# A change to a kernel

A Trainium2 kernel in raw Bass. Each change is traced through the code before it is run; then its result is given, and at the end why.

## The inputs

From the reference program:

~~~python
D_MODEL = 1024
BATCH = 1
SEQ = 2048
DEPTH = 1
MEM_LEN = 256
GLA_HEADS = 4
GLA_DK = D_MODEL // 16
GLA_DV = D_MODEL // 8
GLA_KW = GLA_HEADS * GLA_DK
GLA_WIDTH = GLA_HEADS * GLA_DV
GLA_GATE_RANK = 16
GLA_TAU = 16.0
GLA_CHUNK = 64
CONV_CH = D_MODEL // 4
CONV_WIDTH = 3
XA_HEADS = 4
XA_DH = D_MODEL // 16
XA_WIDTH = XA_HEADS * XA_DH
MIX_WIDTH = GLA_WIDTH + CONV_CH + XA_WIDTH
IN_SIZES = (GLA_KW, GLA_KW, GLA_WIDTH, GLA_WIDTH, GLA_GATE_RANK,
            CONV_CH, CONV_CH, CONV_CH, XA_WIDTH)
IN_COLS = sum(IN_SIZES)
D_FF = 4 * D_MODEL
LN_EPS = 1e-5
RMS_EPS = 1e-6
kernel_name = "hybrid_gla_shortconv_memxattn_deepnorm"
_drawn_inputs = setup_inputs
def setup_inputs(seed: int = 0) -> dict:
    key = jax.random.key(seed)
    ks = jax.random.split(key, 20)
    f32 = jnp.float32
    beta = (8.0 * DEPTH) ** -0.25
    def nrm(k, shape, scale):
        return jax.random.normal(k, shape, f32) * scale
    L = DEPTH
    return {
        "x": jax.random.normal(ks[0], (BATCH, SEQ, D_MODEL), f32),
        "mem": jax.random.normal(ks[1], (BATCH, MEM_LEN, D_MODEL), f32),
        "w_in": nrm(ks[2], (L, D_MODEL, IN_COLS), D_MODEL ** -0.5),
        "w_gate_up": nrm(ks[3], (L, GLA_GATE_RANK, GLA_KW), GLA_GATE_RANK ** -0.5),
        "b_gate": nrm(ks[4], (L, GLA_KW), 0.1),
        "conv_w": nrm(ks[5], (L, CONV_WIDTH, CONV_CH), CONV_WIDTH ** -0.5),
        "gla_norm_g": 1.0 + nrm(ks[6], (L, GLA_DV), 0.02),
        "w_mem_kv": nrm(ks[7], (L, D_MODEL, 2 * XA_WIDTH), D_MODEL ** -0.5),
        "w_out": nrm(ks[8], (L, MIX_WIDTH, D_MODEL), beta * MIX_WIDTH ** -0.5),
        "ln1_g": 1.0 + nrm(ks[9], (L, D_MODEL), 0.02),
        "ln1_b": nrm(ks[10], (L, D_MODEL), 0.02),
        "w_ff1": nrm(ks[11], (L, D_MODEL, D_FF), D_MODEL ** -0.5),
        "w_ff2": nrm(ks[12], (L, D_FF, D_MODEL), beta * D_FF ** -0.5),
        "ln2_g": 1.0 + nrm(ks[13], (L, D_MODEL), 0.02),
        "ln2_b": nrm(ks[14], (L, D_MODEL), 0.02),
    }
def setup_inputs(seed=0):
    import zlib
    import numpy as np
    out = dict(_drawn_inputs(seed))
    spreads = {}
    factors = {'b_gate': 6.1,
     'gla_norm_g': 22.899,
     'ln1_g': 2.734,
     'ln1_b': 2.766,
     'ln2_g': 7.522,
     'ln2_b': 7.883,
     'mem': 3.957,
     'w_mem_kv': 3.886}
    for name, (base, spread) in spreads.items():
        noise = np.random.default_rng([zlib.crc32(name.encode()), seed]).standard_normal(out[name].shape)
        drawn = base * np.exp(spread * noise) if base else spread * noise
        out[name] = __import__('jax').numpy.asarray(drawn.astype(out[name].dtype))
    for name, factor in factors.items():
        out[name] = (out[name] * factor).astype(out[name].dtype)
    return out
~~~

## The kernel

This version passes the check below. Parts that the changes do not touch are left out, as marked.

~~~python
from contextlib import ExitStack
import concourse.bass as bass
from concourse import mybir
F32 = mybir.dt.float32
F32R = mybir.dt.float32r
U8 = mybir.dt.uint8
ALU = mybir.AluOpType
ACT = mybir.ActivationFunctionType
AX_X = mybir.AxisListType.X
P = 128
BLK = 512
CH = 128
NCH = BLK // CH
LEVELS = [1, 2, 4, 8, 16, 32, 64]
DK, DV, HEADS = 64, 128, 4
# ... lines 16 to 25 left out
OB_XA, OB_GLA, OB_USES = 0, 4, 12
AUX_LOW, AUX_GATE, AUX_GLA, AUX_PAIR, AUX_USES = 0, 1, 3, 7, 17
# ... lines 28 to 41 left out
def hybrid_layer(nc, x, mem, w_in, w_gate_up, b_gate, conv_w, gla_norm_g, w_mem_kv, w_out,
                 ln1_g, ln1_b, w_ff1, w_ff2, ln2_g, ln2_b, normed, out):
    S, D = x.shape[1], x.shape[2]
# ... lines 45 to 72 left out
    with ExitStack() as ctx:
        def sb(name, shape, dt=F32):
            return ctx.enter_context(nc.sbuf_tensor(name, shape, dt))
        def sem(name):
            return ctx.enter_context(nc.semaphore(name))
# ... lines 78 to 96 left out
        with ExitStack() as expand:
            def expand_sb(name, shape, dt=F32):
                return expand.enter_context(nc.sbuf_tensor(name, shape, dt))
# ... lines 100 to 109 left out
            with ExitStack() as late:
                ff.x_hi = late.enter_context(nc.sbuf_tensor("x_hi", [P, 4, 7, 512], F32R))
                ff.x_lo = late.enter_context(nc.sbuf_tensor("x_lo", [P, 4, 7, 512], F32R))
            with ExitStack() as early:
                early.enter_context(nc.sbuf_tensor("x_hi_first", [P, 3, 7, 512], F32R))
                x_ops2 = early.enter_context(nc.sbuf_tensor("x_ops2", [P, 1792], F32))
                early.enter_context(nc.sbuf_tensor("x_hi_rest", [P, 1792], F32))
                early.enter_context(nc.sbuf_tensor("x_lo_first", [P, 3, 7, 512], F32R))
                early.enter_context(nc.sbuf_tensor("x_lo_part", [P, 1560], F32))
                x_piece2 = early.enter_context(nc.sbuf_tensor("x_piece2", [P, 1024], F32))
            ff.w_raw = [raw[:, 0, :], raw[:, 1, :], w_b12[:, :], w_b22[:, :]]
            ff.x_piece_of = [x_piece, x_piece2]
            ff.x_ops_of = [ff.x_ops, x_ops2]
        with ExitStack() as contract:
            def contract_sb(name, shape, dt=F32):
                return contract.enter_context(nc.sbuf_tensor(name, shape, dt))
            contract_sb("expand_part", [P, 12288 + 3072])
            ff.acc = [contract_sb("acc0", [P, NT, D]), contract_sb("acc1", [P, NT, D])]
            ff.g1_row = contract_sb("g1_row", [P, D])
            ff.b1_row = contract_sb("b1_row", [P, D])
            ff.g2_row = contract_sb("g2_row", [P, D])
            ff.b2_row = contract_sb("b2_row", [P, D])
        rows = sb("rows", [P, 4, D])
        y_hi = sb("y_hi", [P, KT, BLK], F32R)
        y_lo = sb("y_lo", [P, KT, BLK], F32R)
        xT_hi = sb("xT_hi", [P, KT, BLK], F32R)
        xT_lo = sb("xT_lo", [P, KT, BLK], F32R)
        qT = sb("qT", [P, 2, BLK])
        kT = sb("kT", [P, 2, BLK])
        v_rows = sb("v_rows", [P, NCH, HEADS * DV])
        xqT = sb("xqT", [P, 2, BLK])
        u = sb("u", [P, 2, BLK + 2])
        gate = sb("gate", [P, 2, BLK])
        k_dec = sb("k_dec", [P, BLK])
        b_last = sb("b_last", [P, 2, NCH])
        decay_last = sb("decay_last", [P, 2, NCH])
        k_lev = sb("k_lev", [P, 5, BLK])
# ... lines 147 to 153 stand in the diff
        y_raw = sb("y_raw", [P, 2, BLK])
        xy_raw = sb("xy_raw", [P, 2, BLK])
        xp = sb("xp", [P, 4, M])
        xpT = sb("xpT", [P, 2, 4 * P])
        k_dec_rows = xp[:, 0:2, :].rearrange("p a (b n) -> p (a b) n", n=P)
        probs = xpT[:, 0, 0:2 * CH]
        mkT = sb("mkT", [P, 2, M])
        mv = sb("mv", [P, 2, 256])
        masks = sb("masks", [P, 6, 2 * 64], U8)
        low = sb("low", [P, KT, 2 * RANK], F32R)
        w_gate = sb("w_gate", [2 * RANK, 256])
        xmax, xnmax, xsum, xrec = (few[:, 4 * i:4 * i + 4] for i in range(4))
        taps = few[:, 16:22].rearrange("p (c w) -> p c w", c=2)
        gate_bias = few[:, 22:24]
        rms_g = few[:, 26:27]
        eps_rms = few[:, 27:28]
        lowT = y_raw[0:2 * RANK, 1, :]
        low_raw = gin[:, 0, 0:KT * RANK].rearrange("p (k n) -> p k n", k=KT)
        mask_f = gin[:, 1, 0:384].rearrange("p (l n) -> p l n", l=6)
        main_banks = ctx.enter_context(nc.psum_tensor("main", [P, RING, 512], F32))
# ... lines 174 to 181 stand in the diff
        main_free = [sem(f"main_free{i}") for i in range(RING)]
        sc_done = [sem(f"sc_done{i}") for i in range(2)]
        sc_free = [sem(f"sc_free{i}") for i in range(2)]
        ob_done, ob_free = sem("ob_done"), sem("ob_free")
        aux_done, aux_free = sem("aux_done"), sem("aux_free")
        x_landed = [sem(f"x_landed{i}") for i in range(4)]
        res_landed = [sem(f"res_landed{i}") for i in range(4)]
        stored = [sem(f"stored{i}") for i in range(4)]
        mem_landed = [sem(f"mem_landed{i}") for i in range(2)]
        small_landed, const_done, const_step = sem("small_landed"), sem("const_done"), sem("const_step")
        xt_hi_done = sem("xt_hi_done")
        low_hi_done, low_split = sem("low_hi_done"), sem("low_split")
        ln_stats, ln_rstd, ln_out = sem("ln_stats"), sem("ln_rstd"), sem("ln_out")
        soft_ready = sem("soft_ready")
        expo_ready, exp_ready, prep_ready = sem("expo_ready"), sem("exp_ready"), sem("prep_ready")
        sq_ready, rms_ready, on_ready = sem("sq_ready"), sem("rms_ready"), sem("on_ready")
        gin_ready, yraw_ready, yhi_ready, y_ready = sem("gin_ready"), sem("yraw_ready"), sem("yhi_ready"), sem("y_ready")
        xmax_ready, xp_ready = sem("xmax_ready"), sem("xp_ready")
        act_step, dve_step = sem("act_step"), sem("dve_step")
        ff.banks, ff.main_banks, ff.sc_banks = [sc[0], sc[1], ob, aux], main_banks, sc_banks
        ff.main, ff.xg_banks = main, [[sc[0], sc[1]], [ob, aux]]
        ff.col_landed = sem("col_landed")
        ff.x_piece_landed = [sem(f"x_piece_landed{i}") for i in range(2)]
        ff.xg_done, ff.x_evac, ff.x_sum = sem("xg_done"), sem("x_evac"), sem("x_sum")
        ff.x_hi_done, ff.x_lo_done = sem("x_hi_done"), sem("x_lo_done")
        ff.w1_landed = [sem(f"w1_landed{i}") for i in range(4)]
        ff.w_sum, ff.slot_used = sem("w_sum"), sem("slot_used")
        ff.sem, ff.raw, ff.w_hi, ff.w_lo, ff.ident, ff.eps_ln = sem, raw, w_hi, w_lo, ident, eps_ln
        ff.hi_done, ff.lo_done, ff.row_used = hi_done, lo_done, row_used
        ff.main_free, ff.main_done, ff.stored = main_free, main_done, stored
        ff.first_slot = 28 * NBLK + 4
        ff.h_dram = nc.dram_tensor("h_dram", (2, 7, 16, P, 512), F32, kind="Internal").ap()
        ff.t_dram = nc.dram_tensor("t_dram", (4, 16, P, 512), F32, kind="Internal").ap()
        ff.xop_dram = nc.dram_tensor("xop_dram", (P, 4, 7, 512), F32, kind="Internal").ap()
        block = ctx.enter_context(nc.Block())
        def mixer_blocks_over(eng):
# ... lines 218 to 221 left out
            eng.wait_ge(aux_done, AUX_USES * NBLK)
# ... lines 223 to 376 left out
        def _(pe):
# ... lines 378 to 399 left out
            def row_piece(t, j0, i, c, a_hi, a_lo, kt0):
# ... lines 401 to 407 left out
                tok = slice(P * c, P * c + P)
                for k in range(2):
                    ins = three(main[c][:, :], a_hi[:, kt0 + k, tok], a_lo[:, kt0 + k, tok], hi[:, k, :],
# ... lines 411 to 419 left out
            def aux_turn(t, use):
                pe.wait_ge(aux_free, AUX_USES * t + use)
            def transpose_k(t, hp):
                pe.wait_ge(prep_ready, 2 * t + hp + 1)
                aux_turn(t, AUX_GLA + AUX_PAIR * hp)
                for c in range(NCH):
                    ins = pe.transpose(aux[:, P * c:P * c + P], k_dec[:, CH * c:CH * c + CH], ident[:, :])
                ins.then_inc(aux_done, 1)
            def score(t, hp, c):
                tok = slice(CH * c, CH * c + CH)
                if c == 0:
                    pe.wait_ge(prep_ready, 2 * t + hp + 1)
                for e in range(2):
                    pe.wait_ge(sc_free[e], SC_USES * t + 2 + SC_GLA + 4 * hp + c)
                for l in range(7):
                    if l == 0:
                        k_side = kT[:, hp, tok]
                    elif l < 6:
                        k_side = k_lev[:, l - 1, tok]
                    else:
                        k_side = k_top[:, c, :]
                    for part in range(2 if l < 6 else 1):
                        keys = slice(64 * part, 64 * part + 64)
                        for e in range(2):
                            head = slice(64 * e, 64 * e + 64)
                            ins = pe.matmul(sc[e][keys, 64 * l:64 * l + 64], k_side[head, keys],
                                            q_lev[head, l, 64 * c:64 * c + 64], start=True, stop=True)
                for part in range(2):
                    keys = slice(64 * part, 64 * part + 64)
                    for e in range(2):
                        head = slice(64 * e, 64 * e + 64)
                        ins = pe.matmul(sc[e][keys, 448:449], gate[head, hp, CH * c + 64 * part:CH * c + 64 * part + 64],
                                        ones[head, 0:1], start=True, stop=True)
                        if part == 1:
                            ins.then_inc(sc_done[e], 1)
            def attend(t, hp, c):
                tok = slice(CH * c, CH * c + CH)
                for e in range(2):
                    pe.wait_ge(sc_free[e], SC_USES * t + 2 + SC_GLA + 4 * hp + c + 1)
                pe.wait_ge(ob_free, OB_USES * t + OB_GLA + 4 * hp + c)
                aux_turn(t, AUX_GLA + AUX_PAIR * hp + 1 + c)
                if hp == 0:
# ... lines 462 to 473 stand in the diff
                aux_turn(t, AUX_GLA + AUX_PAIR * hp + 5 + e)
                pe.wait_ge(sq_ready, 4 * t + 2 * hp + e + 1)
                pe.matmul(aux[:, :], ones[:, :], rr[:, e, :], start=True, stop=True).then_inc(aux_done, 1)
            def xattn_score(t, j):
                if j == 0:
                    for i in range(2):
                        pe.wait_ge(main_free[i], turn(t, J_XQ) + 1)
                for e in range(2):
                    pe.wait_ge(sc_free[e], SC_USES * t + 2 + SC_XA + 2 * j)
                for i in range(2):
                    for e in range(2):
                        ins = pe.matmul(sc[e][:, M * i:M * i + M], xqT[64 * e:64 * e + 64, i, P * j:P * j + P],
                                        mkT[64 * e:64 * e + 64, i, :], start=True, stop=True)
                        if i == 1:
                            ins.then_inc(sc_done[e], 1)
            def xattn_transpose(t, j):
                pe.wait_ge(xp_ready, 4 * t + j + 1)
                for m in range(2):
                    pe.wait_ge(sc_free[m], SC_USES * t + 2 + SC_XA + 2 * j + 1)
                    for h in range(4):
                        ins = pe.transpose(sc[m][:, P * h:P * h + P], xp[:, h, P * m:P * m + P], ident[:, :])
                    ins.then_inc(sc_done[m], 1)
            def xattn_attend(t, j):
                pe.wait_ge(sc_free[0], SC_USES * t + 2 + SC_XA + 2 * j + 2)
                pe.wait_ge(sc_free[1], SC_USES * t + 2 + SC_XA + 2 * j + 2)
                pe.wait_ge(ob_free, OB_USES * t + OB_XA + j)
                for i in range(2):
                    for m in range(2):
                        for e in range(2):
                            ins = pe.matmul(ob[64 * e:64 * e + 64, P * i:P * i + P],
                                            mv[:, m, P * i + 64 * e:P * i + 64 * e + 64],
                                            xpT[:, m, P * (2 * i + e):P * (2 * i + e) + P],
                                            start=(m == 0), stop=(m == 1))
                ins.then_inc(ob_done, 1)
            def mixer_block(t, with_out):
# ... lines 509 to 519 left out
                for k in range(KT):
                    pe.matmul(aux[0:2 * RANK, :], low[:, k, :], xT_lo[:, k, :], start=k == 0, stop=False)
                    ins = pe.matmul(aux[0:2 * RANK, :], low[:, k, :], xT_hi[:, k, :], start=False, stop=k == KT - 1)
                ins.then_inc(aux_done, 1)
                for i in range(2):
                    column_tile(t, J_XQ + i)
                    aux_turn(t, AUX_GATE + i)
                    pe.matmul(aux[:, :], w_gate[:, P * i:P * i + P], lowT, start=True, stop=True
                              ).then_inc(aux_done, 1)
# ... lines 529 to 563 left out
                for c in range(1, NCH):
# ... lines 565 to 572 left out
                for c in range(NCH):
# ... lines 574 to 596 left out
            for i in range(2):
                pe.wait_ge(lo_done, 3 + i)
                for m in range(2):
                    for k in range(4):
                        tok = slice(P * m, P * m + P)
                        ins = three(main[2 + m][:, 0:256], xT_hi[:, 4 * i + k, tok], xT_lo[:, 4 * i + k, tok],
# ... lines 603 to 613 left out
            pe.wait_ge(ob_free, OB_USES * NBLK)
            pe.wait_ge(aux_free, AUX_USES * NBLK)
# ... lines 616 to 638 left out
        def _(act):
            def split(t, j):
                act.wait_ge(raw_landed[j % RAW], 16 * (raw_turn(t, j) + 1))
                reuse(act, t, j)
                act.activation(w_hi[:, j % RING, :], raw[:, j % RAW, :], ACT.Copy).then_inc(hi_done, 1)
# ... lines 644 to 647 left out
            def xT_part(n, uses, b, j):
                act.wait_ge(sc_done[b], uses + 1)
                act.activation(xT_hi[:, 4 * b:4 * b + 4, P * j:P * j + P],
                               sc[b][:, :].rearrange("p (k n) -> p k n", k=4), ACT.Copy).then_inc(xt_hi_done, 1)
# ... lines 652 to 654 left out
                    return
                if i in (2, 5):
                    j = J_H0 if i == 2 else J_H1
                    act.wait_ge(main_free[j % 4], turn(t, j) + 1)
                else:
                    act.wait_ge(yraw_ready, 6 * t + {0: -1, 1: 0, 3: 2, 4: 3}[i])
            def y_part(t, i):
                if i < 2:
                    if not (isinstance(t, int) and t == 0):
                        tile_done(t, J_OUT_B + 3)
                    src = xy_raw[:, i, :]
                    act.wait_ge(ob_free, OB_USES * t + OB_XA + 4)
                else:
                    act.wait_ge(yraw_ready, 6 * t + i - 2 + 1)
                    src = y_raw[:, i % 2, :]
                act.activation(y_hi[:, Y_TILE[i], :], src, ACT.Copy).then_inc(yhi_ready, 1)
            def gate_copy(t, h, steps):
                act.wait_ge(aux_done, AUX_USES * t + AUX_GATE + h + 1)
                act.activation(gate[:, h, :], aux[:, :], ACT.Identity, bias=gate_bias[:, h:h + 1]
                               ).then_inc(aux_free, 1)
                act.wait_ge(aux_free, AUX_USES * t + AUX_GATE + h + 1)
                act.wait_ge(on_ready, 4 * t)
                steps.mark(act.activation(rr[:, h, :], gate[:, h, :], ACT.Abs))
                steps.settle()
                steps.mark(act.activation(rr[:, h, :], rr[:, h, :], ACT.Exp, scale=-1.0))
                steps.settle()
                act.activation(rr[:, h, :], rr[:, h, :], ACT.Ln, bias=ones[:, 0:1]).then_inc(soft_ready, 1)
            def exponentials_q(t, hp):
                act.wait_ge(expo_ready, 4 * t + 2 * hp + 1)
                act.activation(q_lev[:, :, :], q_lev[:, :, :], ACT.Exp, scale=1.0 / TAU).then_inc(exp_ready, 1)
            def exponentials_k(t, hp):
                act.wait_ge(expo_ready, 4 * t + 2 * hp + 2)
                for l in range(1, 6):
                    view = level_view(k_lev[:, l - 1, :], LEVELS[l])[:, :, 0:LEVELS[l]]
                    act.activation(view, view, ACT.Exp, scale=1.0 / TAU)
# ... lines 690 to 696 stand in the diff
                act.wait_ge(aux_done, AUX_USES * t + AUX_GLA + AUX_PAIR * hp + 1)
# ... lines 698 to 708 stand in the diff
                for e in range(2):
                    act.activation(rr[:, e, :], oT[:, e, :], ACT.Square).then_inc(sq_ready, 1)
            def inverse_rms(t, hp, e):
                use = AUX_USES * t + AUX_GLA + AUX_PAIR * hp + 5 + e
                act.wait_ge(aux_done, use + 1)
                act.activation(rr[:, e, :], aux[:, :], ACT.Ln, scale=1.0 / DV, bias=eps_rms[:, :]).then_inc(aux_free, 1)
                act.wait_ge(aux_free, use + 1)
                act.activation(rr[:, e, :], rr[:, e, :], ACT.Exp, scale=-0.5).then_inc(rms_ready, 1)
            def sigmoid(t, g, steps):
                tile_done(t, GATE_TILE[g])
                use = (1, 2, 4, 5)[g]
                gate_in(t, use)
                buf = gin[:, use % 2, :]
                steps.mark(act.activation(buf, main[GATE_TILE[g] % 4][:, :], ACT.Exp, scale=-1.0))
                steps.settle()
                steps.mark(act.activation(buf, buf, ACT.Ln, bias=ones[:, 0:1]))
                steps.settle()
                act.activation(buf, buf, ACT.Exp, scale=-1.0).then_inc(gin_ready, 1)
            def conv_c(t, ch):
                j = (J_C0, J_C1)[ch]
                tile_done(t, j)
                gate_in(t, 3 * ch)
                act.activation(gin[:, ch, :], main[j % 4][:, :], ACT.Copy).then_inc(main_free[j % 4], 1)
            def copy_tile(t, j, dst, scale=1.0):
                tile_done(t, j)
                act.activation(dst, main[j % 4][:, :], ACT.Copy, scale=scale).then_inc(main_free[j % 4], 1)
            def normalise(t, c, steps):
                act.wait_ge(ln_stats, 4 * (t - 1) + c + 1)
                steps.mark(act.activation(rstd[:, c:c + 1], mvar[:, c, 1:2], ACT.Ln, bias=eps_ln[:, :]))
                steps.settle()
                steps.mark(act.activation(rstd[:, c:c + 1], rstd[:, c:c + 1], ACT.Exp, scale=-0.5))
                steps.settle()
                steps.mark(act.activation(nmean[:, c:c + 1], nmean[:, c:c + 1], ACT.Copy, scale=rstd[:, c:c + 1]))
                steps.settle()
                act.activation(rows[:, c, :], rows[:, c, :], ACT.Identity, scale=rstd[:, c:c + 1],
                               bias=nmean[:, c:c + 1]).then_inc(ln_out, 1)
            def mixer_block(t, with_out, steps):
                for j in range(4):
                    for b in range(2):
                        xT_part(8 * t + 4 + 2 * j + b, SC_USES * t + 2 + SC_XT + j, b, j)
                    if with_out and j > 0:
                        next_split(t, J_OUT_A + j - 1)
                    elif not with_out and j in (1, 2):
                        split(0, J_Q + j - 1)
                if with_out:
                    next_split(t, J_OUT_A + 3)
                act.wait_ge(aux_done, AUX_USES * t + AUX_LOW + 1)
                act.wait_ge(y_ready, 8 * t)
                act.activation(lowT, aux[0:2 * RANK, :], ACT.Copy).then_inc(aux_free, 1)
                for i in range(2):
                    copy_tile(t, J_XQ + i, xqT[:, i, :], DK ** -0.5)
                    gate_copy(t, i, steps)
                    next_split(t, J_XQ + i)
                copy_tile(t, J_Q, qT[:, 0, :], DK ** -0.5)
                next_split(t, J_Q)
                for j in range(4):
                    act.wait_ge(xmax_ready, 4 * t + j + 1)
                    for e in range(2):
                        act.wait_ge(sc_done[e], SC_USES * t + 2 + SC_XA + 2 * j + 1)
                        for i in range(2):
                            ins = act.activation(xp[:, 2 * i + e, :], sc[e][:, M * i:M * i + M], ACT.Exp,
                                                 bias=xnmax[:, 2 * e + i:2 * e + i + 1],
                                                 accum_out=xsum[:, 2 * i + e:2 * i + e + 1])
                        ins.then_inc(sc_free[e], 1)
                    act.wait_ge(sc_done[0], SC_USES * t + 2 + SC_XA + 2 * j + 2)
                    act.activation(xpT[:, 0, :], sc[0][:, :], ACT.Copy).then_inc(sc_free[0], 1)
                    if j == 0:
                        copy_tile(t, J_Q + 1, qT[:, 1, :], DK ** -0.5)
                        next_split(t, J_Q + 1)
                    elif with_out:
                        next_split(t, J_OUT_B + j - 1)
                    elif j >= 2:
                        copy_tile(t, J_K + j - 2, kT[:, j - 2, :])
                        next_split(t, J_K + j - 2)
# ... lines 783 to 789 stand in the diff
                    next_split(t, J_OUT_B + 3)
                    copy_tile(t, J_K, kT[:, 0, :])
                    next_split(t, J_K)
                y_part(t, 0)
                y_part(t, 1)
                if with_out:
                    copy_tile(t, J_K + 1, kT[:, 1, :])
                    next_split(t, J_K + 1)
                conv_c(t, 0)
                next_split(t, J_C0)
                next_split(t, J_H0)
                if with_out:
                    for c in range(4):
                        normalise(t, c, steps)
                copy_k_dec(t, 0)
                for i in range(3):
                    next_split(t, J_V + i)
                for i in range(4):
                    copy_tile(t, J_V + i, v_rows[:, i, :])
                next_split(t, J_V + 3)
                copy_o(t, 0, 0)
                copy_o(t, 0, 1)
                next_split(t, J_B0)
                copy_o(t, 0, 2)
                sigmoid(t, 0, steps)
                exponentials_q(t, 1)
                copy_o(t, 0, 3)
                square(t, 0)
                exponentials_k(t, 1)
                next_split(t, J_G0)
                inverse_rms(t, 0, 0)
                sigmoid(t, 1, steps)
                next_split(t, J_G1)
                y_part(t, 2)
                inverse_rms(t, 0, 1)
# ... lines 825 to 854 left out
            act.activation(low[:, :, 0:RANK], low_raw, ACT.Copy).then_inc(low_hi_done, 1)
            for i in range(4):
                act.wait_ge(main_done, i + 1)
                if i < 2:
                    act.activation(mkT[:, i, :], main[i][:, 0:M], ACT.Copy).then_inc(main_free[i], 1)
                    split(0, 4 + i)
                else:
                    act.activation(mv[:, i - 2, :], main[i][:, 0:256], ACT.Copy).then_inc(main_free[i], 1)
# ... lines 863 to 901 left out
        def _(dve):
# ... lines 903 to 910 left out
            def xT_part(n, b, j):
                dve.wait_ge(xt_hi_done, n + 1)
                dst = (slice(None), slice(4 * b, 4 * b + 4), slice(P * j, P * j + P))
                dve.tensor_tensor(xT_lo[dst], sc[b][:, :].rearrange("p (k n) -> p k n", k=4), xT_hi[dst].bitcast(F32),
                                  ALU.subtract).then_inc(sc_free[b], 1)
            def log_decays(t, hp, steps):
# ... lines 917 to 920 left out
                for c in range(NCH):
                    steps.mark(dve.tensor_tensor_scan(gate[:, hp, CH * c:CH * c + CH], ones[:, :],
                                                      gate[:, hp, CH * c:CH * c + CH], 0.0, ALU.mult, ALU.add))
                steps.settle()
                steps.mark(dve.tensor_copy(b_last[:, hp, :], gate[:, hp, CH - 1:BLK:CH]))
# ... lines 926 to 936 left out
            def exponents_k(t, hp):
# ... lines 938 to 942 left out
                dve.tensor_tensor(k_dec[:, :].rearrange("p (c w) -> p c w", w=CH),
                                  b_last[:, hp, :].unsqueeze(2).to_broadcast([P, NCH, CH]),
                                  gate[:, hp, :].rearrange("p (c w) -> p c w", w=CH), ALU.subtract
                                  ).then_inc(expo_ready, 1)
            def decayed(t, hp):
                for j in (J_Q + hp, J_K + hp):
                    dve.wait_ge(main_free[j % 4], turn(t, j) + 1)
                dve.wait_ge(exp_ready, 4 * t + 2 * hp + 1)
                for l, s in enumerate(LEVELS):
                    dst = q_lev[:, l, :].rearrange("p (n w) -> p n w", w=s)
                    dve.tensor_tensor(dst, dst, level_view(qT[:, hp, :], s)[:, :, s:2 * s], ALU.mult)
                dve.wait_ge(exp_ready, 4 * t + 2 * hp + 2)
                dve.tensor_tensor(gate[:, hp, :], qT[:, hp, :], kT[:, hp, :], ALU.mult)
                for l, s in enumerate(LEVELS[1:], 1):
                    dve.tensor_tensor(k_side(l), k_side(l), level_view(kT[:, hp, :], s)[:, :, 0:s], ALU.mult)
                dve.tensor_tensor(q_dec[:, :], q_dec[:, :], qT[:, hp, :], ALU.mult)
                dve.tensor_tensor(k_dec[:, :], k_dec[:, :], kT[:, hp, :], ALU.mult).then_inc(prep_ready, 1)
            def mask_scores(t, hp, c, steps):
                use = SC_USES * t + 2 + SC_GLA + 4 * hp + c + 1
                if isinstance(t, int) and t == 0 and hp == 0 and c == 0:
                    dve.wait_ge(const_done, 3)
                for e in range(2):
                    dve.wait_ge(sc_done[e], use)
                    steps.mark(dve.tensor_scalar(probs[:, CH * e:CH * e + CH], ident[:, :], sc[e][:, 448:449],
                                                 None, ALU.mult))
                steps.settle()
                steps.mark(dve.tensor_copy(level_view(probs[0:64, :], 64)[:, :, 64:128], sc_banks[0:64, :, 384:448]))
                for l, s in enumerate(LEVELS[:6]):
                    steps.settle()
                    dve.nop(nofuse=True)
                    dst = probs.rearrange("p (e n w) -> p e n w", e=2, w=2 * s)[:, :, :, s:2 * s]
                    mask = masks[:, l, :].rearrange("p (e n w) -> p e n w", e=2, w=s)
                    src = sc_banks[:, :, 64 * l:64 * l + 64].rearrange("p e (n w) -> p e n w", w=s)
                    if l < 5:
                        steps.mark(dve.copy_predicated(dst, mask, src))
                        continue
                    for e in range(2):
# ... lines 980 to 991 stand in the diff
                    dve.scalar_tensor_tensor(out=oT[:, e, :], in0=oT[:, e, :], scalar=rms_g[:, 0:1], in1=rr[:, e, :],
                                             op0=ALU.mult, op1=ALU.mult).then_inc(on_ready, 1)
            def silu(t, g):
                j, use = GATE_TILE[g], (1, 2, 4, 5)[g]
                buf = gin[:, use % 2, :]
                dve.wait_ge(gin_ready, 4 * t + g + 1)
                dve.tensor_tensor(buf, buf, main[j % 4][:, :], ALU.mult).then_inc(main_free[j % 4], 1)
            def y_place(t, i):
                dve.wait_ge(y_ready, 8 * t + max(i - 1, 2))
            def gated(t, g):
                j, use, i = GATE_TILE[g], (1, 2, 4, 5)[g], (3, 4, 6, 7)[g]
                dve.wait_ge(on_ready, 4 * t + g + 1)
                dve.wait_ge(main_free[j % 4], turn(t, j) + 1)
                y_place(t, i)
                dve.tensor_tensor(y_raw[:, i % 2, :], oT[:, g % 2, :], gin[:, use % 2, :], ALU.mult
                                  ).then_inc(yraw_ready, 1)
            def conv_input(t, ch, j, steps):
                steps.mark(dve.tensor_copy(u[:, ch, 0:2], u[:, ch, BLK:BLK + 2]))
                steps.settle()
                tile_done(t, j)
                c_tile = J_C0 if ch == 0 else J_C1
                dve.wait_ge(main_free[c_tile % 4], turn(t, c_tile) + 1)
                dve.tensor_tensor(u[:, ch, 2:BLK + 2], gin[:, ch, :], main[j % 4][:, :], ALU.mult
                                  ).then_inc(main_free[j % 4], 1)
            def conv(t, ch, j, steps):
                acc = y_raw[:, ch, :]
                h_tile = J_H0 if ch == 0 else J_H1
                dve.wait_ge(main_free[h_tile % 4], turn(t, h_tile) + 1)
                y_place(t, 2 + 3 * ch)
                steps.mark(dve.tensor_scalar(acc, u[:, ch, 0:BLK], taps[:, ch, 0:1], None, ALU.mult))
                for w in (1, 2):
                    steps.settle()
                    steps.mark(dve.scalar_tensor_tensor(out=acc, in0=u[:, ch, w:w + BLK], scalar=taps[:, ch, w:w + 1],
                                                        in1=acc, op0=ALU.mult, op1=ALU.add))
                steps.settle()
                tile_done(t, j)
                dve.tensor_tensor(acc, acc, main[j % 4][:, :], ALU.mult).then_inc(yraw_ready, 1)
                dve.wait_ge(yraw_ready, 6 * t + 3 * ch + 1)
                dve.tensor_copy(xmax[:, 0:1], main[j % 4][:, 0:1]).then_inc(main_free[j % 4], 1)
            def output_tile(t, j0, half, c):
# ... lines 1032 to 1035 left out
                dve.scalar_tensor_tensor(out=dst, in0=dst, scalar=ALPHA, in1=main[c][:, :],
                                         op0=ALU.mult, op1=ALU.add).then_inc(main_free[c], 1)
            def statistics(t, j0, c, steps):
# ... lines 1039 to 1045 left out
                dve.tensor_scalar(nmean[:, c:c + 1], mvar[:, c, 0:1], -1.0, None, ALU.mult).then_inc(ln_stats, 1)
            def softmax_max(t, j, steps):
# ... lines 1048 to 1052 left out
                dve.tensor_scalar(xnmax[:, :], xmax[:, :], -1.0, None, ALU.mult).then_inc(xmax_ready, 1)
            def softmax_norm(t, j, steps):
# ... lines 1055 to 1058 left out
                for h in range(4):
                    ins = dve.tensor_scalar(xp[:, h, :], xp[:, h, :], xrec[:, h:h + 1], None, ALU.mult)
                ins.then_inc(xp_ready, 1)
            def mixer_block(t, with_out, steps):
# ... lines 1063 to 1119 left out
                update_state(t, 0, 1)
                mask_scores(t, 0, 2, steps)
                conv(t, 0, J_B0, steps)
                update_state(t, 0, 2)
                mask_scores(t, 0, 3, steps)
                exponents_q(t, 1)
                exponents_k(t, 1)
                silu(t, 0)
                update_state(t, 0, 3)
                next_split(t, J_B0)
                decayed(t, 1)
                next_split(t, J_G0)
                next_split(t, J_G1)
                mask_scores(t, 1, 0, steps)
                normalise_o(t, 0)
                gated(t, 0)
                silu(t, 1)
                gated(t, 1)
                update_state(t, 1, 0)
                mask_scores(t, 1, 1, steps)
                next_split(t, J_C1)
                conv_input(t, 1, J_H1, steps)
                update_state(t, 1, 1)
                mask_scores(t, 1, 2, steps)
                next_split(t, J_H1)
                update_state(t, 1, 2)
                mask_scores(t, 1, 3, steps)
                conv(t, 1, J_B1, steps)
                update_state(t, 1, 3)
                next_split(t, J_B1)
                silu(t, 2)
                next_split(t, J_G2)
                normalise_o(t, 1)
                gated(t, 2)
                silu(t, 3)
# ... lines 1155 to 1161 stand in the diff
            for m in range(2):
                for b in range(2):
                    xT_part(2 * m + b, b, m)
            split(0, 2)
            split(0, 3)
            dve.wait_ge(low_hi_done, 1)
            dve.tensor_tensor(low[:, :, RANK:2 * RANK], low_raw, low[:, :, 0:RANK].bitcast(F32), ALU.subtract
                              ).then_inc(low_split, 1)
            split(0, 4)
            split(0, 5)
            dve.wait_ge(const_done, 2)
            steps = Steps(dve, dve_step, 0)
            mixer_block(0, False, steps)
            assert steps.count == DVE_STEPS_FIRST, steps.count
            for t in range(1, NBLK):
                steps = Steps(dve, dve_step, DVE_STEPS_FIRST + DVE_STEPS * (t - 1))
                mixer_block(t, True, steps)
                assert steps.count == DVE_STEPS, steps.count
            steps = Steps(dve, dve_step, DVE_STEPS_FIRST + DVE_STEPS * (NBLK - 1))
            split(NBLK, 4)
            x_sums(dve, ff, 0)
            split(NBLK, 5)
            x_sums(dve, ff, 1)
            x_low(dve, ff, 0)
            x_sums(dve, ff, 2)
            x_low(dve, ff, 1)
            split(NBLK, 6)
            x_sums(dve, ff, 3)
            x_low(dve, ff, 2)
            for c in range(4):
                output_tile(NBLK, 0, 0, c)
            split(NBLK, 7)
            x_sums(dve, ff, 4)
            x_low(dve, ff, 3)
            slot_low(dve, ff, 0)
# ... lines 1197 to 1279 left out
def x_parts(ff, q):
    kt, tok = q // 2, slice(256 * (q % 2), 256 * (q % 2) + 256)
    ops = ff.x_ops_of[piece_set(q)][:, 0:1792].rearrange("p (o n) -> p o n", o=7)
    return ops, ff.x_hi[:, kt, :, tok], ff.x_lo[:, kt, :, tok]
def x_high(act, ff, q):
# ... lines 1285 to 1288 left out
    act.activation(hi, ops, ACT.Copy).then_inc(ff.x_hi_done, 1)
# ... lines 1290 to 1297 left out
def slot_high(act, ff, m):
# ... lines 1299 to 1313 left out
    act.activation(ff.w_hi[:, n % RING, :], slot_tile(ff, m), ACT.Copy).then_inc(ff.hi_done, 1)
def slot_sum(dve, ff, m):
# ... lines 1316 to 1318 left out
    if o == 1:
        dve.wait_ge(ff.w1_landed[1], 16 * (chunk + 1))
        dve.wait_ge(ff.w1_landed[3], 16 * (chunk + 1))
        dve.tensor_tensor(s14, b21, b22, ALU.add).then_inc(ff.w_sum, 1)
# ... lines 1323 to 1339 left out
def feed_forward(nc, block, ff, w1_v, w2_rows, normed, out_rows, ln1_g, ln1_b, ln2_g, ln2_b, HALF, NT):
# ... lines 1341 to 1371 left out
    def back_tile(r):
        at, o = (slice(2 * (r % 2), 2 * (r % 2) + 2), X_OF[r // 2])
# ... lines 1374 to 1459 left out
    def _(pool):
        for chunk in range(HALF_CHUNKS):
# ... lines 1462 to 1465 left out
            kt, tok = chunk // 2, slice(256 * (chunk % 2), 256 * (chunk % 2) + 256)
            pool.dma_start(ff.xop_dram[:, kt, :, tok], ff.x_ops[:, 0:1792].rearrange("p (o n) -> p o n", o=7)
# ... lines 1468 to 1510 left out
        for row in (g1_row, b1_row):
            pool.tensor_scalar(row[:, :], row[:, :], ALPHA, None, ALU.mult).then_inc(row_scaled, 1)
        pool.wait_ge(row_scaled, 2)
        def init(hf):
            for i, (c, d) in enumerate(INIT_ORDER):
                if hf == 0 and i < 4:
                    load_acc(0, 4 + i, 8 + i)
                cols = slice(512 * d, 512 * d + 512)
                pool.wait_ge(acc_landed[hf][c], 16)
                pool.tensor_tensor(acc[hf][:, c, cols], acc[hf][:, c, cols], g1_row[:, cols], ALU.mult
                                   ).then_inc(init_step, 1)
                pool.wait_ge(init_step, 16 * hf + i + 1)
                pool.tensor_tensor(acc[hf][:, c, cols], acc[hf][:, c, cols], b1_row[:, cols], ALU.add
                                   ).then_inc(init_done, 1)
        def finish(hf, c):
            n = NT * hf + c + 1
            pool.wait_ge(ln_out, n)
            pool.tensor_tensor(acc[hf][:, c, :], acc[hf][:, c, :], g2_row[:, :], ALU.mult).then_inc(scale_step, 1)
            pool.wait_ge(scale_step, n)
            pool.tensor_tensor(acc[hf][:, c, :], acc[hf][:, c, :], b2_row[:, :], ALU.add).then_inc(out_ready, 1)
# ... lines 1531 to 1547 left out
    def _(pe):
        three = three_products(pe)
        def expand(chunk):
            a, b = pairs[chunk % 2], pairs[1 - chunk % 2]
            for o in range(PRODUCTS):
# ... lines 1553 to 1573 left out
                for f in range(2):
                    cols = slice(P * f, P * f + P)
# ... lines 1576 to 1584 left out
        def piece(hf, p, k, t):
            n = FIRST + EXPAND_SLOTS + CONTRACT_SLOTS * hf + KF * p + k
            bank = groups[(hf + p) % 2 if p < 6 else hf][t]
            tok = slice(P * t, P * t + P)
            return three(bank[:, :], w_hi[:, n % RING, tok], w_lo[:, n % RING, tok],
# ... lines 1590 to 1618 left out
    def _(act):
        def snapshot(chunk, i, src):
# ... lines 1621 to 1628 left out
            act.activation(tile[:, :, :], src[:, :, :], ACT.Copy).then_inc(snap_done, 1)
# ... lines 1630 to 1634 left out
        def x_back_high(r):
# ... lines 1636 to 1638 left out
            act.activation(hi, raw, ACT.Copy).then_inc(x_back_hi, 1)
        def normalise(hf, c):
# ... lines 1641 to 1645 left out
            act.activation(nmean[:, c:c + 1], nmean[:, c:c + 1], ACT.Copy, scale=rstd[:, c:c + 1]
# ... lines 1647 to 1706 left out
    def _(dve):
# ... lines 1708 to 1713 left out
        def join_statistics(c):
# ... lines 1715 to 1719 left out
            dve.tensor_scalar(nmean[:, c:c + 1], mvar[:, c, 0:1], -1.0, None, ALU.mult).then_inc(ln_stats, 1)
# ... lines 1721 to 1724 left out
        def completed(chunk, i, src, tile):
            dve.wait_ge(slot_used, PRODUCTS * chunk + 4 + i)
            dve.wait_ge(snap_done, 3 * chunk + 3)
            dve.tensor_tensor(tile[:, :, :], src[:, :, :], tile[:, :, :], ALU.add).then_inc(z_done, 1)
# ... lines 1729 to 1740 left out
        def add(hf, p, t):
# ... lines 1742 to 1746 left out
            dve.tensor_tensor(dst, dst, bank[:, :], ALU.add).then_inc(fo_free, 1)
        for chunk in range(CHUNKS):
# ... lines 1749 to 1775 left out
            dve.tensor_tensor(h_s1[:, :, :], z12[:, :, :], z22[:, :, :], ALU.add).then_inc(hs_ready, 1)
# ... lines 1777 to 1788 left out
        for hf in range(2):
            for p in range(PRODUCTS):
                for k in range(KF):
                    s = CONTRACT_SLOTS * hf + KF * p + k
                    if k == 0 and s > 0:
                        h0, p0 = (hf, p - 1) if p else (hf - 1, 6)
                        dve.wait_ge(slot_used, product_done(h0, p0))
                        for t in range(4):
                            add(h0, p0, t)
# ... lines 1798 to 1806 left out
        for t in range(4):
            dve.wait_ge(fo_last, t + 1)
            add(1, 6, t)
# ... lines 1810 to 1812 left out
        for i, c in enumerate(range(TAIL, NT)):
            dve.wait_ge(ln_out, NT + c + 1)
            dve.tensor_tensor(acc[1][:, c, :], acc[1][:, c, :], g2_row[:, :], ALU.mult).then_inc(tail_step, 1)
            dve.wait_ge(tail_step, i + 1)
            dve.tensor_tensor(acc[1][:, c, :], acc[1][:, c, :], b2_row[:, :], ALU.add).then_inc(tail_ready, 1)
# ... lines 1818 to 1831 left out
    B, S, D = inputs["x"].shape
# ... lines 1833 to 1837 left out
~~~

## The check

Each version is built for the chip and then run in the instruction-level simulator with its race detector on. The run must end, and the outputs must be finite and agree with the reference within bounds. A version can fail by a data race, a semaphore race, a deadlock, NaN or inf, wrong values, a read of memory that it has not written, or a refusal by the build. The simulator fills memory that was never written with NaN and refuses most reads of bytes that still belong to an earlier tile.

## Change 1, to the kernel above

~~~diff
--- before.py
+++ after.py
@@ -147,7 +147,8 @@
         k_top = sb("k_top", [P, NCH, 64])
         q_lev = sb("q_lev", [P, 7, BLK // 2])
         q_dec = sb("q_dec", [P, BLK])
-        state = sb("state", [P, 2, 2, DV])
+        state = sb("state", [P, 2, DV])
+        sb("not_used", [P, 2, DV])
         oT = sb("oT", [P, 2, BLK])
         rr = sb("rr", [P, 2, BLK])
         gin = sb("gin", [P, 2, BLK])
@@ -174,8 +175,8 @@
         main = [main_banks[:, i, :] for i in range(RING)]
         sc_banks = ctx.enter_context(nc.psum_tensor("sc", [P, 2, 512], F32))
         sc = [sc_banks[:, i, :] for i in range(2)]
-        ob = ctx.enter_context(nc.psum_tensor("ob", [P, 512], F32))
-        aux = ctx.enter_context(nc.psum_tensor("aux", [P, 512], F32))
+        o_banks = ctx.enter_context(nc.psum_tensor("o", [P, 2, 512], F32))
+        ob, aux = (o_banks[:, i, :] for i in range(2))
         raw_landed = [sem(f"raw_landed{i}") for i in range(RAW)]
         hi_done, lo_done, row_used = sem("hi_done"), sem("lo_done"), sem("row_used")
         main_done = sem("main_done")
@@ -462,12 +463,12 @@
                     pe.wait_ge(main_free[c], turn(t, J_V) + 1)
                 for e in range(2):
                     vh = v_rows[:, c, DV * (2 * hp + e):DV * (2 * hp + e) + DV]
-                    pe.matmul(ob[:, DV * e:DV * e + CH], vh, probs[:, CH * e:CH * e + CH], start=True, stop=False)
-                    ins = pe.matmul(ob[:, DV * e:DV * e + CH], state[:, hp, e, :], q_dec[:, tok],
-                                    start=False, stop=True)
-                ins.then_inc(ob_done, 1)
+                    pe.matmul(o_banks[:, e, 0:CH], vh, probs[:, CH * e:CH * e + CH], start=True, stop=False)
                 for e in range(2):
-                    ins = pe.matmul(aux[64 * e:64 * e + 64, 0:DV], k_dec_rows[:, c, 64 * e:64 * e + 64],
+                    head = slice(64 * e, 64 * e + 64)
+                    pe.matmul(o_banks[:, e, 0:CH], state[head, hp, :], q_dec[head, tok], start=False, stop=True)
+                for e in range(2):
+                    ins = pe.matmul(aux[64 * e:64 * e + 64, DV:2 * DV], k_dec_rows[:, c, 64 * e:64 * e + 64],
                                     v_rows[:, c, DV * (2 * hp + e):DV * (2 * hp + e) + DV], start=True, stop=True)
                 ins.then_inc(aux_done, 1)
             def mean_square(t, hp, e):
@@ -690,7 +691,7 @@
                 act.activation(k_top[:, :, :], k_top[:, :, :], ACT.Exp, scale=1.0 / TAU)
                 act.activation(k_dec[:, :], k_dec[:, :], ACT.Exp, scale=1.0 / TAU)
                 if hp == 1:
-                    act.wait_ge(ob_done, OB_USES * t + OB_GLA + 4)
+                    act.wait_ge(aux_done, AUX_USES * t + AUX_GLA + 1 + NCH)
                 act.activation(q_dec[:, :], gate[:, hp, :], ACT.Exp, scale=1.0 / TAU)
                 act.activation(decay_last[:, hp, :], b_last[:, hp, :], ACT.Exp, scale=1.0 / TAU).then_inc(exp_ready, 1)
             def copy_k_dec(t, hp):
@@ -698,11 +699,10 @@
                 act.activation(k_dec_rows[:, :, :], aux[:, :].rearrange("p (c n) -> p c n", c=NCH), ACT.Copy
                                ).then_inc(aux_free, 1)
             def copy_o(t, hp, c):
-                act.wait_ge(ob_done, OB_USES * t + OB_GLA + 4 * hp + c + 1)
+                act.wait_ge(aux_free, AUX_USES * t + AUX_GLA + AUX_PAIR * hp + 1 + c + 1)
                 if c == 0:
                     act.wait_ge(yraw_ready, 6 * t + 3 * hp)
-                act.activation(oT[:, :, CH * c:CH * c + CH], ob[:, 0:2 * CH].rearrange("p (e n) -> p e n", e=2),
-                               ACT.Copy).then_inc(ob_free, 1)
+                act.activation(oT[:, :, CH * c:CH * c + CH], o_banks[:, :, 0:CH], ACT.Copy).then_inc(ob_free, 1)
             def square(t, hp):
                 act.wait_ge(on_ready, 4 * t + 2 * hp)
                 act.wait_ge(ob_free, OB_USES * t + OB_GLA + 4 * hp + 4)
@@ -783,7 +783,7 @@
                     if j == 1:
                         exponentials_q(t, 0)
                         exponentials_k(t, 0)
-                    act.wait_ge(ob_done, OB_USES * t + OB_XA + j + 1)
+                    act.wait_ge(ob_done, 4 * t + j + 1)
                     act.activation(xy_raw[:, :, P * j:P * j + P], ob[:, 0:2 * P].rearrange("p (i n) -> p i n", i=2),
                                    ACT.Copy).then_inc(ob_free, 1)
                 if with_out:
@@ -980,12 +980,8 @@
                         dve.copy_predicated(dst[:, e], mask[:, e], src[:, e]).then_inc(sc_free[e], 1)
             def update_state(t, hp, c):
                 dve.wait_ge(aux_done, AUX_USES * t + AUX_GLA + AUX_PAIR * hp + 1 + c + 1)
-                for e in range(2):
-                    r = slice(64 * e, 64 * e + 64)
-                    ins = dve.scalar_tensor_tensor(out=state[r, hp, e, :], in0=state[r, hp, e, :],
-                                                   scalar=decay_last[r, hp, c:c + 1], in1=aux[r, 0:DV],
-                                                   op0=ALU.mult, op1=ALU.add)
-                ins.then_inc(aux_free, 1)
+                dve.scalar_tensor_tensor(out=state[:, hp, :], in0=state[:, hp, :], scalar=decay_last[:, hp, c:c + 1],
+                                         in1=aux[:, DV:2 * DV], op0=ALU.mult, op1=ALU.add).then_inc(aux_free, 1)
             def normalise_o(t, hp):
                 for e in range(2):
                     dve.wait_ge(rms_ready, 4 * t + 2 * hp + e + 1)
@@ -1155,7 +1151,7 @@
                 gated(t, 3)
                 next_split(t, J_G3)
             dve.memset(k_lev[:, :, :], 0.0)
-            dve.memset(state[:, :, :, :], 0.0)
+            dve.memset(state[:, :, :], 0.0)
             dve.memset(u[:, :, :], 0.0)
             split(0, 0)
             split(0, 1)
~~~

### Trace

1. Hunks in diff order.
   - `state` goes from `[P, 2, 2, DV]` to `[P, 2, DV]`, with a `not_used` filler.
   - `ob` and `aux` become two slices of one PSUM tensor `"o"`.
   - `attend` puts head e's output in `o_banks[:, e, 0:CH]`, contracts the state over 64 partitions, moves the update product to `aux[.., DV:2*DV]`, and drops the `ob_done` increment.
   - The `q_dec` overwrite waits on `aux_done`.
   - `copy_o` waits on `aux_free` and reads both banks.
   - The cross-attention copy waits `ob_done >= 4*t + j + 1`.
   - `update_state` becomes one instruction over 128 partitions.
   - The memset follows the new shape.

2. Space and operand form. The old `state` took 2·2·128·4 = 2048 bytes per partition; the new pair takes 1024 + 1024, so later addresses stay put. PSUM holds `main` with 4 banks (`j % 4` indexes it), `sc` with 2 and `o` with 2, eight in all. `ob` and `aux` are now access patterns, like `sc[0]`, which is indexed and rearranged the same way (`sc[b][:, :].rearrange`). `ff.banks` already mixes in such slices. Nothing here gives the build a reason to refuse.

3. Does the 64-row contraction compute the same value? Previously `state[:, hp, e, :]` was written only in rows 64e..64e+63, and the memset left the other half zero. Now `state[head, hp, :]` with `q_dec[head, tok]` drops only the zero terms. Both operands start at partition 64e, the form `score` uses with `k_side[head, keys]`. The stationary operand is 64×128 and the moving one 64×128, giving 128×128 in columns 0:128.

4. Do the written bits survive within the accumulation? PE order for one c is:
   - full matmul to bank 0 with start;
   - full matmul to bank 1 with start;
   - state matmul e=0 added to bank 0;
   - state matmul e=1 added to bank 1;
   - update products to bank 1, columns 128:256, partitions 0:64 and then 64:128, each with start.

   PSUM in the Trainium skill says `start` clears the bits of the whole bank over the quadrants written, not the data. The two openers are in different banks, so neither disturbs the other. The update products clear bank 1's bits only after head 1's sum is complete, and columns 0:128 keep their data for the reader. The second update product writes quadrants 2 and 3 and leaves the first alone. The sums are intact.

5. Could two row tiles meet in one bank? The e=0 state matmul uses rows 0-63 and bank 0; e=1 uses rows 64-127 and bank 1. These are the pair that may overlap, and their banks differ. Every other neighbour inside `attend` uses all 128 rows and so shares rows with either tile. The skill's TensorE page has MATMULs start and complete in program order, so the single increment on the last update product covers all six.

6. `update_state`. `aux[64e.., 128:256]` holds head e's product and `state[64e.., hp, :]` head e's state. `decay_last[:, hp, c:c+1]` is written on all partitions by the exponential of `b_last`. It is one PSUM tensor input, one SBUF tensor input and an SBUF scalar, all starting at partition 0: legal. It increments `aux_free` once, as before. State read after write: `attend` c waits `aux_turn(.., 1 + c)`, which update c-1 satisfies. Write after read: update c waits for the `aux_done` that follows the state matmuls.

7. Is bank 1 ever touched by two engines at once? Take t=0, hp=0, c=0.
   - `copy_k_dec` frees use 3, so `aux_free` = 4.
   - `attend` waits `aux_free >= 4` and `ob_free >= 4`, writes, and makes `aux_done` 5.
   - Update 0 waits 5, reads bank 1, and makes `aux_free` 5.
   - `copy_o` waits 3 + 1 + 0 + 1 = 5, reads both banks, and makes `ob_free` 5.
   - `attend` c=1 waits `ob_free >= 5` and `aux_free >= 5` before any matmul.

   DVE, ACT and PE are therefore chained. For c=3, update gives `aux_free` 8, which would admit `mean_square` use 8. That also waits `sq_ready`, incremented by `square`, which follows `copy_o(0, 3)` on ACT and waits `ob_free` 8. `transpose_k` for hp=1 waits `aux_free >= 10`, past both `inverse_rms` frees. For hp=1, c=3 update gives `aux_free` 15 and the copy waits 3 + 7 + 1 + 3 + 1 = 15. The next block's low matmul waits 17, again after the copy. A middle block adds only 17t and 12t.

8. `ob_done` lost eight increments per block; only `xattn_attend` still increments it. Block t's j-th value is 4t + j + 1, as the new wait states: 1..4 in block 0, 5..8 in block 1. Both printed waits with the old base 12 are changed or replaced. The printed end waits use `ob_free` at `OB_USES * NBLK`, and copies still supply 4 + 8 = 12 per block. A further `ob_done` wait, if any, would be in unseen lines.

9. `q_dec` for hp=1 is overwritten after `aux_done >= 17t + 3 + 1 + 4 = 17t + 8`. Uses 3 to 7 have then completed, so `attend(0, 3)` has read `q_dec`. The next block's overwrite follows `copy_o(1, 3)`, whose wait needs `aux_free` from the last update.

10. Did the stronger `copy_o` wait close a cycle? DVE before update(0,2) runs `conv(t, 0, J_B0)`. That needs tile H0 freed, tile B0 done and early `y_ready`; no printed ACT work after `copy_o(0, 2)` feeds it. Before update(0,3) DVE runs `exponents_q`, `exponents_k` and `silu(t, 0)`. The silu needs `sigmoid(t, 0)`, which ACT issues before `copy_o(0, 3)`. No cycle in pair 0. Update(1,0) needs `inverse_rms` for both heads and `sigmoid(t, 1)`, all printed before the omitted ACT section.

11. Pair 1 has further edges. Update(1,1) follows `conv_input(t, 1, J_H1)`, which needs `conv_c(t, 1)` on ACT; update(1,3) follows `conv(t, 1, J_B1)`, which needs `y_ready` 8t + 4. If ACT issued `copy_o(1, 1)` ahead of `conv_c(t, 1)`, there would be a cycle. Lines 825 to 854, which hold that order, are left out, so this remains a residual risk only.

12. Shapes and other buffers. `o_banks[:, :, 0:CH]` is 128×2×128, matching `oT[:, :, CH*c:CH*c+CH]`; both slices were written by `attend`, so nothing unwritten is read. The skill's advanced-details page allows one instruction to read several PSUM banks. `probs` is rewritten by `mask_scores(t, 0, 2)` only after update(0,1) has seen the `aux_done` of `attend` 1, so no reader is overtaken.

13. Weighing. Values, bits, bank sharing and counts close as far as the printed lines show. The riskiest new access is ACT's read of bank 1 in `copy_o`, beside DVE's read and PE's next write. It is closed by `act.wait_ge(aux_free, ...)` on one side and `pe.wait_ge(ob_free, ...)` on the other. The remaining doubt is the unseen ACT order in pair 1. The forecast is a pass.

Verdict before the run: it passes the check (chance of passing: 83 in 100).

### Result

The version passed the check. It also gave the right result on a Trainium2 chip.

## Why change 1 passed

A near version failed with a data race:

~~~text
RaceCondition: Single-core race (core 0)
READ(masks) without proper synchronization with prior op WRITE(x_piece2) that updates x_piece_landed1 to 48, but this READ only waited on x_piece_landed1 >= 0. The prior op is SDMA packets on SWDGE queue 0 (qPoolDynamic) engines 0,1,2,3,4,5,6,7,8,9,10,11,12,13,14,15 (#61 on engine 0).
Prior Instruction I-558 :  PL DMACopy out=[dt.float32@x_piece2_set+512:[[1024, 128], [256, 2], [1, 128]]] in=[dt.float32@normed_dram_set+786432:[[1024, 128], [131072, 2], [1, 128]]] queue=qPoolDynamic mode=Copy oob_is_err=True cce_op=AluOpType.bypass single_packet=False ant_dge_precooked=False  update:S[x_piece_landed1]+=16
[cut]
~~~

From that version to this one:

~~~diff
--- before.py
+++ after.py
@@ -149,4 +149,5 @@
         q_dec = sb("q_dec", [P, BLK])
         state = sb("state", [P, 2, DV])
+        sb("not_used", [P, 2, DV])
         oT = sb("oT", [P, 2, BLK])
         rr = sb("rr", [P, 2, BLK])
~~~

The easiest break is not in the arithmetic but in the SBUF layout. `x_piece2` is entered in the `early` stack and released before `rows`, `state` and `masks` are allocated, so its bytes can be used again by them. A Pool DMA fills `x_piece2` while DVE may still read mixer tensors.

The old `state` took 2·2·128·4 = 2048 bytes per partition. The new one takes 2·128·4 = 1024, and `sb("not_used", [P, 2, DV])` adds the other 1024. Everything allocated after it, `masks` included, keeps its old address.

The near version lacks only that line, so later tensors sit 1024 bytes lower. Its message names a WRITE of `x_piece2` by the Pool DMA (I-558) and a READ of `masks` that waited only on `x_piece_landed1 >= 0`. The reader is likely `copy_predicated` in `mask_scores`; the message does not name that instruction. A part of `masks` must then have come to share bytes with `x_piece2`. The sizes in lines 100 to 109 are left out, so the exact overlap cannot be added up.

The deciding rule is from the code and the message: two tensors whose allocation scopes let them share bytes, and which do share them, need their accesses ordered when one of the two is a write. With the filler, the reported pair no longer arises. The DMA's own guard is in left-out lines.

The trace in hindsight. The forecast was right. Step 2 holds the deciding fact, "so later addresses stay put", but it treats this as a space check. It never says that `x_piece2` is released before `masks` is allocated, and the last step ranks the bank 1 read as riskiest.

Step 8 is false in "Both printed waits with the old base 12": three printed waits on `ob_done` used `OB_USES`, and all three were changed.

The result settles step 11's doubt about the order of `conv_c(t, 1)` in pair 1, and step 8's about an unseen `ob_done` wait, as far as the check can show. Step 9's claim that the next block's overwrite "follows `copy_o(1, 3)`" also rested on left-out ACT lines.

To carry over. When a change shrinks a buffer in a kernel that overlays tensors through closed allocation scopes, check which later tensors move and whether they land on bytes that another engine or a DMA writes without a wait. A filler that nothing reads can be what keeps them apart.
